# A change to a kernel

A Trainium2 kernel in Tile for eight cores. Each change is traced through the code before it is run; then its result is given, and at the end why.

## The reference

~~~python
import math
import jax
import jax.numpy as jnp
from jax import lax
import numpy as np
D_MODEL = 1024
BATCH = 1
SEQ = 256
DEPTH = 1
D_MIX = D_MODEL
CONV_WIDTH = D_MIX // 2
CONV_GROUPS = 8
CONV_K = 3
GLA_WIDTH = D_MIX - CONV_WIDTH
GLA_HEADS = 4
GLA_DV = GLA_WIDTH // GLA_HEADS
GLA_DK = GLA_DV // 2
GLA_RANK = 16
GLA_NORMALIZER = 16.0
GLA_CHUNK = 64
N_EXPERTS = 32
TOP_K = 4
D_FF = D_MODEL
SWIGLU_LIMIT = 7.0
SWIGLU_ALPHA = 1.702
MOE_BLOCK = 256
RMS_EPS = 1e-5
D_IN = 3 * CONV_WIDTH + 2 * GLA_HEADS * GLA_DK + 2 * GLA_WIDTH + GLA_RANK
kernel_name = "hybrid_conv_gla_moe_block"
def rmsnorm(x, g):
    xf = x.astype(jnp.float32)
    y = xf * lax.rsqrt(jnp.mean(xf * xf, axis=-1, keepdims=True) + RMS_EPS)
    return (y * g.astype(jnp.float32)).astype(x.dtype)
def gla_chunked(q, k, v, log_a):
    bsz, nh, s, dk = q.shape
    dv = v.shape[-1]
    n = s // GLA_CHUNK
    q = q.reshape(bsz, nh, n, GLA_CHUNK, dk)
    k = k.reshape(bsz, nh, n, GLA_CHUNK, dk)
    v = v.reshape(bsz, nh, n, GLA_CHUNK, dv)
    b = jnp.cumsum(log_a.reshape(bsz, nh, n, GLA_CHUNK, dk), axis=3)
    b_last = b[..., -1:, :]
    q_dec = q * jnp.exp(b)
    k_dec = k * jnp.exp(-b)
    mask = jnp.tril(jnp.ones((GLA_CHUNK, GLA_CHUNK), dtype=bool))
    scores = jnp.where(mask, jnp.einsum('bhncd,bhnjd->bhncj', q_dec, k_dec), 0.0)
    o_intra = jnp.einsum('bhncj,bhnjv->bhncv', scores, v)
    kv = jnp.einsum('bhncd,bhncv->bhndv', k * jnp.exp(b_last - b), v)
    decay = jnp.exp(b_last[..., 0, :])
    def step(state, inp):
        dec, kv_n = inp
        return dec[..., None] * state + kv_n, state
    init = jnp.zeros((bsz, nh, dk, dv), q.dtype)
    _, s_before = lax.scan(step, init, (jnp.moveaxis(decay, 2, 0), jnp.moveaxis(kv, 2, 0)))
    s_before = jnp.moveaxis(s_before, 0, 2)
    o_inter = jnp.einsum('bhncd,bhndv->bhncv', q_dec, s_before)
    return (o_intra + o_inter).reshape(bsz, nh, s, dv)
def hybrid_mixer(h, w_in, conv_w, w_gk_up, b_gk_up, gla_norm_g, w_out):
    bsz, s, _ = h.shape
    sizes = [CONV_WIDTH, CONV_WIDTH, CONV_WIDTH, GLA_HEADS * GLA_DK, GLA_HEADS * GLA_DK,
             GLA_WIDTH, GLA_WIDTH, GLA_RANK]
    splits = [int(v) for v in np.cumsum(sizes)[:-1]]
    proj = h @ w_in
    u_h, gate_b, gate_c, q, k, v, g_out, gk_low = jnp.split(proj, splits, axis=-1)
    u = gate_c * u_h
    u_pad = jnp.pad(u, ((0, 0), (CONV_K - 1, 0), (0, 0)))
    conv = conv_w[0] * u_pad[:, 0:s]
    for i in range(1, CONV_K):
        conv = conv + conv_w[i] * u_pad[:, i:i + s]
    y_conv = gate_b * conv
    gk = gk_low @ w_gk_up + b_gk_up
    log_a = jax.nn.log_sigmoid(gk.astype(jnp.float32)) / GLA_NORMALIZER
    def heads(t, d):
        return t.astype(jnp.float32).reshape(bsz, s, GLA_HEADS, d).transpose(0, 2, 1, 3)
    o = gla_chunked(heads(q, GLA_DK) * (GLA_DK ** -0.5), heads(k, GLA_DK),
                    heads(v, GLA_DV), heads(log_a, GLA_DK))
    o = rmsnorm(o, gla_norm_g)
    o = o.transpose(0, 2, 1, 3).reshape(bsz, s, GLA_WIDTH).astype(h.dtype)
    y_gla = o * jax.nn.silu(g_out)
    return jnp.concatenate([y_conv, y_gla], axis=-1) @ w_out
def moe(h, w_router, b_router, w_gate_up, b_gate_up, w_down, b_down):
    bsz, s, d = h.shape
    t = bsz * s
    xf = h.reshape(t, d)
    logits = (xf @ w_router + b_router).astype(jnp.float32)
    top_v, top_i = lax.top_k(logits, TOP_K)
    gates = jax.nn.softmax(top_v, axis=-1).astype(h.dtype)
    tk = t * TOP_K
    e_flat = top_i.reshape(tk).astype(jnp.int32)
    tok_flat = jnp.repeat(jnp.arange(t, dtype=jnp.int32), TOP_K)
    gate_flat = gates.reshape(tk)
    counts = jnp.zeros((N_EXPERTS,), jnp.int32).at[e_flat].add(1)
    padded = ((counts + MOE_BLOCK - 1) // MOE_BLOCK) * MOE_BLOCK
    pad_end = jnp.cumsum(padded)
    pad_start = pad_end - padded
    grp_start = jnp.cumsum(counts) - counts
    order = jnp.argsort(e_flat, stable=True)
    e_sorted = e_flat[order]
    dest = pad_start[e_sorted] + (jnp.arange(tk, dtype=jnp.int32) - grp_start[e_sorted])
    n_rows = (-(-tk // MOE_BLOCK)) * MOE_BLOCK + N_EXPERTS * MOE_BLOCK
    n_blocks = n_rows // MOE_BLOCK
    row_tok = jnp.full((n_rows,), t, jnp.int32).at[dest].set(tok_flat[order])
    row_gate = jnp.zeros((n_rows,), h.dtype).at[dest].set(gate_flat[order])
    block_expert = jnp.minimum(
        jnp.searchsorted(pad_end, jnp.arange(n_blocks, dtype=jnp.int32) * MOE_BLOCK, side='right'),
        N_EXPERTS - 1).astype(jnp.int32)
    x_pad = jnp.concatenate([xf, jnp.zeros((1, d), xf.dtype)], axis=0)
    x_blocks = x_pad[row_tok].reshape(n_blocks, MOE_BLOCK, d)
    def expert_block(args):
        xb, eid = args
        gu = xb @ w_gate_up[eid] + b_gate_up[eid]
        gate = jnp.minimum(gu[:, :D_FF], SWIGLU_LIMIT)
        up = jnp.clip(gu[:, D_FF:], -SWIGLU_LIMIT, SWIGLU_LIMIT)
        glu = gate * jax.nn.sigmoid(gate * SWIGLU_ALPHA)
        return ((up + 1.0) * glu) @ w_down[eid] + b_down[eid]
    out = lax.map(expert_block, (x_blocks, block_expert)).reshape(n_rows, d)
    y = jnp.zeros((t + 1, d), h.dtype).at[row_tok].add(out * row_gate[:, None])[:t]
    return y.reshape(bsz, s, d)
def setup_float32(seed: int = 0) -> dict:
    key = jax.random.key(0)
    ks = jax.random.split(key, 17)
    f32 = jnp.float32
    def nrm(k, shape, scale):
        return jax.random.normal(k, shape, f32) * scale
    return {
        "x": nrm(ks[0], (BATCH, SEQ, D_MODEL), 1.0),
        "norm_mix_g": 1.0 + nrm(ks[1], (DEPTH, D_MODEL), 0.02),
        "w_in": nrm(ks[2], (DEPTH, D_MODEL, D_IN), D_MODEL ** -0.5),
        "conv_w": nrm(ks[3], (DEPTH, CONV_K, CONV_WIDTH), CONV_K ** -0.5),
        "w_gk_up": nrm(ks[4], (DEPTH, GLA_RANK, GLA_HEADS * GLA_DK), GLA_RANK ** -0.5),
        "b_gk_up": nrm(ks[5], (DEPTH, GLA_HEADS * GLA_DK), 0.1),
        "gla_norm_g": 1.0 + nrm(ks[6], (DEPTH, GLA_DV), 0.02),
        "w_out": nrm(ks[7], (DEPTH, D_MIX, D_MODEL), D_MIX ** -0.5),
        "norm_ffn_g": 1.0 + nrm(ks[8], (DEPTH, D_MODEL), 0.02),
        "w_router": nrm(ks[9], (DEPTH, D_MODEL, N_EXPERTS), D_MODEL ** -0.5),
        "b_router": nrm(ks[10], (DEPTH, N_EXPERTS), 0.01),
        "w_gate_up": nrm(ks[11], (DEPTH, N_EXPERTS, D_MODEL, 2 * D_FF), D_MODEL ** -0.5),
        "b_gate_up": nrm(ks[12], (DEPTH, N_EXPERTS, 2 * D_FF), 0.02),
        "w_down": nrm(ks[13], (DEPTH, N_EXPERTS, D_FF, D_MODEL), D_FF ** -0.5),
        "b_down": nrm(ks[14], (DEPTH, N_EXPERTS, D_MODEL), 0.02),
        "norm_final_g": 1.0 + nrm(ks[15], (D_MODEL,), 0.02),
    }
def reference_float32(x, norm_mix_g, w_in, conv_w, w_gk_up, b_gk_up, gla_norm_g, w_out,
              norm_ffn_g, w_router, b_router, w_gate_up, b_gate_up, w_down, b_down,
              norm_final_g):
    for l in range(DEPTH):
        h = rmsnorm(x, norm_mix_g[l])
        x = x + hybrid_mixer(h, w_in[l], conv_w[l], w_gk_up[l], b_gk_up[l],
                             gla_norm_g[l], w_out[l])
        h = rmsnorm(x, norm_ffn_g[l])
        x = x + moe(h, w_router[l], b_router[l], w_gate_up[l], b_gate_up[l],
                    w_down[l], b_down[l])
    return rmsnorm(x, norm_final_g)
_drawn_inputs = setup_float32
def setup_float32(seed=0):
    import zlib
    import numpy as np
    out = dict(_drawn_inputs(seed))
    spreads = {}
    factors = {'gla_norm_g': 3.248,
     'b_router': 2.917,
     'b_gate_up': 6.225,
     'b_down': 7.204,
     'norm_final_g': 2.868}
    for name, (base, spread) in spreads.items():
        noise = np.random.default_rng([zlib.crc32(name.encode()), seed]).standard_normal(out[name].shape)
        drawn = base * np.exp(spread * noise) if base else spread * noise
        out[name] = jnp.asarray(drawn.astype(out[name].dtype))
    for name, factor in factors.items():
        out[name] = (out[name] * factor).astype(out[name].dtype)
    return out
def setup_inputs():
    return {k: jnp.asarray(v).astype(jnp.bfloat16) for k, v in setup_float32(0).items()}
def reference(**inputs):
    out = reference_float32(**{k: v.astype(jnp.float32) for k, v in inputs.items()})
    return jax.tree.map(lambda v: v.astype(jnp.bfloat16), out)
~~~

## The kernel

This version passes the check below. Lines that stand in the diff are not repeated here, as marked.

~~~python
# ... lines 1 to 5 stand in the diff
ALU = mybir.AluOpType
ACT = mybir.ActivationFunctionType
AX = mybir.AxisListType
EPS = 1e-5
GROUPS = [list(range(8))]
C = 64
def input_shard_spec():
    r8 = ("core_a", "core_b", "hbm")
    return {
        "conv_w": (None, None, r8),
        "w_gk_up": (None, None, ("core_a", "core_b")),
        "b_gk_up": (None, ("core_a", "core_b")),
        "gla_norm_g": (None, "hbm"),
        "w_gate_up": (None, r8, None, None),
        "b_gate_up": (None, r8, None),
        "w_down": (None, r8, None, None),
        "b_down": (None, r8, None),
    }
def kernel(tc, ins, outs):
# ... lines 25 to 30 stand in the diff
    x_d = ins["x"][0]
    out_d = outs[0][0]
    def dep(a, b):
# ... lines 34 to 70 stand in the diff
        xown = T("xown", [32, 1024], BF)
# ... lines 72 to 88 stand in the diff
            d = nc.sync.dma_start(out=out, in_=in_)
            if len(stream) >= 3:
                dep(d, stream[-3])
# ... lines 92 to 122 stand in the diff
        mc16 = T("mc16", [128, 128])
        G.tensor_scalar(mc16[:], mc[:], 1.0 / 16, None, ALU.mult)
        ms16 = T("ms16", [128, 128])
        G.affine_select(out=ms16[:], in_=ones_f[:], pattern=[[-1, 128]], compare_op=ALU.is_gt, fill=0.0, base=0, channel_multiplier=1)
# ... lines 127 to 133 stand in the diff
        io_s = T("io_s", [128, C])
        G.iota(io_s[:], pattern=[[1, C]], base=0, channel_multiplier=0, allow_small_or_imprecise_dtypes=True)
        ek_f = T("ek_f", [128, 16])
        V.tensor_reduce(ek_f[:], ident_f[:].rearrange("k (r m) -> k m r", r=8), axis=AX.X, op=ALU.add)
        ej = T("ej", [128, 2, 32], BF)
# ... lines 139 to 178 stand in the diff
                PE.matmul(p[0:m, :], wi[:, dt, c0:c0 + m], hT[:, dt, :], start=dt == 0, stop=dt == 7)
            return p
# ... lines 181 to 187 stand in the diff
        for j in range(2):
            PE.matmul(gg_ps[:, j, :], gkl[0:17, j * 128:(j + 1) * 128], wup[:], start=True, stop=True)
        la_a = T("la_a", [128, 2, 64])
        S.activation(la_a[:], gg_ps[:], ACT.Abs)
        la_m = T("la_m", [128, 2, 64])
        V.tensor_scalar(la_m[:], gg_ps[:], 0.0, None, ALU.min)
        S.activation(la_a[:], la_a[:], ACT.Exp, scale=-1.0)
        S.activation(la_a[:], la_a[:], ACT.Ln, bias=1.0)
        la = T("la", [128, 2, 128])
# ... lines 197 to 252 stand in the diff
            intra.append(PE.matmul(o_ps[:, j * 128:(j + 1) * 128], vt[:, j, :], sT[:, j, :], start=j == 0, stop=False, skip_group_check=True))
# ... lines 254 to 288 stand in the diff
                p = ps([128, 512])
# ... lines 290 to 296 stand in the diff
                cc.wait_inc(sem, inc, acquire=[dst])
            def ag(dst, src, sem):
# ... lines 299 to 305 stand in the diff
                cs = slice(h * 512, (h + 1) * 512)
                PE.matmul(p[:], ident[0:32, 0:32], xown[:, cs], start=True, stop=False)
                for j in range(2):
                    PE.matmul(p[:], ej[:, j, :], rx[:, j, cs], start=False, stop=j == 1)
                S.activation(junk[0:32, cs], p[:], ACT.Square, accum_out=ss2[:, h:h + 1])
                V.tensor_copy(x1[:, cs], p[:])
            r2 = T("r2", [32, 1])
            V.tensor_tensor(r2[:], ss2[:, 0:1], ss2[:, 1:2], ALU.add)
            V.tensor_scalar(r2[:], r2[:], 1.0 / 1024, EPS, ALU.mult, ALU.add)
            G.tensor_tensor(r2[:], r2[:], mhalf[:], ALU.pow)
            hx = T("hx", [32, 1056], BF)
            wrg = T("wrg", [128, 8, 32])
            for dt in range(8):
                G.tensor_scalar(wrg[:, dt, :], wr_b[:, dt, :], vecT[:, 8 + dt:9 + dt], None, ALU.mult)
            x1t_ps = ps([128, 8, 32])
            for dt in range(8):
                PE.transpose(x1t_ps[:, dt, :], x1[:, dt * 128:(dt + 1) * 128], ident_f[0:32, 0:32])
            x1t = T("x1t", [128, 8, 32])
            S.copy(x1t[:], x1t_ps[:])
            V.scalar_tensor_tensor(hx[:, 0:1024], x1[:], r2[:], gffb[:], ALU.mult, ALU.mult)
            lg_ps = ps([32, 32])
            for dt in range(8):
                PE.matmul(lg_ps[:], x1t[:, dt, :], wrg[:, dt, :], start=dt == 0, stop=dt == 7)
            lg = T("lg", [32, 32])
            V.scalar_tensor_tensor(lg[:], lg_ps[:], r2[:], brb[:], ALU.mult, ALU.add)
            mx, mi = T("mx", [32, 8]), T("mi", [32, 8], U32)
            V.max(mx[:], lg[:])
            V.max_index(mi[:], mx[:], lg[:])
            mif = T("mif", [32, 4])
            V.tensor_copy(mif[:], mi[:, 0:4])
            nm = T("nm", [32, 1])
            V.tensor_scalar(nm[:], mx[:, 0:1], -1.0, None, ALU.mult)
            ex, es = T("ex", [32, 4]), T("es", [32, 1])
            S.activation(ex[:], mx[:, 0:4], ACT.Exp, bias=nm[:], accum_out=es[:])
            V.reciprocal(es[:], es[:])
            V.tensor_scalar(ex[:], ex[:], es[:], None, ALU.mult)
            eq = T("eq", [32, 4, 32])
            V.tensor_tensor(eq[:], io_s[0:32, 0:32].unsqueeze(1).to_broadcast([32, 4, 32]), mif[:].unsqueeze(2).to_broadcast([32, 4, 32]), ALU.is_equal)
            V.tensor_tensor(eq[:], eq[:], ex[:].unsqueeze(2).to_broadcast([32, 4, 32]), ALU.mult)
            gsum = T("gsum", [32, 32])
            V.tensor_reduce(gsum[:], eq[:].rearrange("p k e -> p e k"), axis=AX.X, op=ALU.add)
            V.tensor_copy(hx[:, 1024:1056], gsum[:])
            ag(hall[:], hx[:], cc.sems[1])
            gf = T("gf", [128, 2, 4])
            V.tensor_copy(gf[:], hall[:, :, bass.ds(1024 + 4 * pid_v, 4)])
            mk = T("mk", [128, 2, 4], BF)
# ... lines 352 to 358 stand in the diff
            V.tensor_tensor(po[:], po[:], pos_ps[:], ALU.add)
            sel = T("sel", [128, 2, 4, C], BF)
            selg = T("selg", [128, 2, 4, C], BF)
            for j in range(2):
# ... lines 363 to 376 stand in the diff
                for j in range(2):
                    PE.transpose(p[:, st, j * 128:(j + 1) * 128], selg[:, j, 2 * st:2 * st + 2].rearrange("p e s -> p (e s)"), ident[:])
            V.tensor_copy(selT[:], p[:])
# ... lines 380 to 385 stand in the diff
                    PE.matmul(o, bgu[:, ft * 128:(ft + 1) * 128], ind[:, e, :], start=ft % 8 == 0, stop=False, skip_group_check=True)
# ... lines 387 to 393 stand in the diff
                V.tensor_scalar(um, up[:], 7.0, -7.0, ALU.min, ALU.max)
                V.scalar_tensor_tensor(um, um, 1.0, gm, ALU.add, ALU.mult)
# ... lines 396 to 402 stand in the diff
                do = wk.tile([128, 2, 256], BF, name="do")
                for st in range(2):
                    p = ps([128, 256])
                    for h in range(2):
                        e = 2 * st + h
# ... lines 408 to 414 stand in the diff
                    p = ps([128, 256])
                    for st in range(2):
                        PE.matmul(p[:], selT[:, st, j * 128:(j + 1) * 128], do[:, st, :], start=st == 0, stop=st == 1)
# ... lines 418 to 432 stand in the diff
~~~

## The check

Each version is built for the chip and then run in the instruction-level simulator with its race detector on. The run must end, and the outputs must be finite and agree with the reference within bounds. A version can fail by a data race, a semaphore race, a deadlock, NaN or inf, wrong values, a read of memory that it has not written, or a refusal by the build. The simulator fills memory that was never written with NaN and refuses most reads of bytes that still belong to an earlier tile. Tile gives a tile its slot at its first write; tiles of one tag take their slots in the order in which the code first writes them, while other ready work may be reordered; a deadlock over slots is found when the kernel is built. The race detector takes semaphore waits and drains, with what follows from them, as order. Queue order serves between TensorE's matmuls and transposes, except in the row-tile case below; on another engine it does not order a compute instruction's write after an earlier compute instruction's read, whatever the distance. It also counts as data races, when nothing orders them, two engines on one PSUM bank and 32-partition quadrant, reads included; two matmuls from different row tiles of one tiling mode into one bank and quadrant; and two Pool instructions in which different Q7 cores both read or both write the same 16 partitions, the cores being counted from each operand's start partition. A wait on an engine's compute instruction covers its earlier compute instructions. Most reads of SBUF or PSUM bytes last written under another tensor's name are refused, padding included.

## Change 1, to the kernel above

~~~diff
--- before.py
+++ after.py
@@ -1,5 +1,6 @@
 from concourse import mybir
 import concourse.bass as bass
+FH = mybir.dt.float16
 BF = mybir.dt.bfloat16
 F32 = mybir.dt.float32
 U32 = mybir.dt.uint32
@@ -25,6 +26,7 @@
     nc = tc.nc
     V, S, PE, G = nc.vector, nc.scalar, nc.tensor, nc.gpsimd
     pid = nc.sync.partition_id()
+    pid_a = nc.scalar.partition_id()
     pid_v = nc.vector.partition_id()
     head = pid // 2
     other = pid + 1 - 2 * (pid % 2)
@@ -34,37 +36,51 @@
         tc.add_manual_dep(a.ins, b.ins.name, mybir.DependencyInfo(mybir.DependencyClass.Sync, mybir.DependencyReason.DATA), reason="pace")
     def order(a, b):
         tc.add_manual_dep(a.ins, b.ins.name, mybir.DependencyInfo(mybir.DependencyClass.NoSync, mybir.DependencyReason.DATA), reason="order")
-    with tc.sbuf_pool(name="sb", bufs=1) as sb, tc.sbuf_pool(name="wgu", bufs=7) as wgup, \
+    with tc.sbuf_pool(name="sb", bufs=1) as sb, tc.sbuf_pool(name="wgu", bufs=28) as wgup, \
          tc.sbuf_pool(name="wk", bufs=2) as wk, tc.psum_pool(name="ps", bufs=8) as psp:
         def T(name, shape, dt=F32, tag=None):
             return sb.tile(shape, dt, name=name, tag=tag or name)
         def ps(shape, dt=F32):
             return psp.tile(shape, dt, name="ps", tag="ps")
+        S.preload_act_table_set("natural_log_exp_and_others")
+        ones_b = T("ones_b", [128, 512], BF)
+        V.memset(ones_b[:], 1.0)
+        ones_f = T("ones_f", [128, 128])
+        G.memset(ones_f[:], 1.0)
+        ident_f = T("ident_f", [128, 128])
+        G.affine_select(out=ident_f[:], in_=ones_f[:], pattern=[[-1, 128]], compare_op=ALU.is_equal, fill=0.0, base=0, channel_multiplier=1)
+        identh = T("identh", [128, 128], FH)
+        V.tensor_copy(identh[:], ident_f[:])
+        ident = T("ident", [128, 128], BF)
+        V.tensor_copy(ident[:], ident_f[:])
+        epst = T("epst", [128, 1])
+        V.memset(epst[:], EPS)
         x_sb = T("x_sb", [128, 2, 1024], BF, "s0")
-        for j in range(2):
-            nc.sync.dma_start(out=x_sb[:, j, :], in_=x_d[j * 128:(j + 1) * 128, :])
-        vec = T("vec", [32, 128], BF)
-        V.memset(vec[:], 0.0)
-        S.dma_start(out=vec[0:8, :], in_=ins["norm_mix_g"][0].rearrange("(a p) -> a p", p=128))
-        S.dma_start(out=vec[8:16, :], in_=ins["norm_ffn_g"][0].rearrange("(a p) -> a p", p=128))
-        S.dma_start(out=vec[16:19, 0:64], in_=ins["conv_w"][0])
-        S.dma_start(out=vec[19:20, 64:128], in_=ins["gla_norm_g"][:, :])
-        wup_b = T("wup_b", [17, 64], BF)
-        S.dma_start(out=wup_b[0:16, :], in_=ins["w_gk_up"][0])
-        S.dma_start(out=wup_b[16:17, :], in_=ins["b_gk_up"][:, :])
+        vecA = T("vecA", [8, 128], BF)
+        nc.sync.dma_start(out=x_sb[:, 0, :], in_=x_d[0:128, :])
+        S.dma_start(out=x_sb[:, 1, :], in_=x_d[128:256, :])
+        S.dma_start(out=vecA[:], in_=ins["norm_mix_g"][0].rearrange("(a p) -> a p", p=128))
         wi = T("wi", [128, 8, 528], BF, "s2")
         wv = ins["w_in"][0].rearrange("(a p) c -> p a c", p=128)
-        def ldw(dst, n, off):
-            return nc.sync.dma_start(out=wi[:, :, dst:dst + n], in_=wv[:, :, bass.ds(off, n)])
-        nc.sync.dma_start(out=wi[:, :, 512:528], in_=wv[:, :, 3072:3088])
-        ldw(192, 64, 1792 + 64 * head)
-        ldw(64, 64, 1536 + 64 * head)
-        ldw(256, 64, 2048 + 64 * other)
-        ldw(320, 64, 2048 + 64 * pid)
-        ldw(448, 64, 2560 + 64 * pid)
-        ldw(0, 64, 64 * pid)
-        ldw(384, 64, 1024 + 64 * pid)
-        ldw(128, 64, 512 + 64 * pid)
+        def ldw(eng, dst, n, off):
+            return eng.dma_start(out=wi[:, :, dst:dst + n], in_=wv[:, :, off if isinstance(off, slice) else bass.ds(off, n)])
+        ldw(S, 512, 16, slice(3072, 3088))
+        ldw(nc.sync, 192, 64, 1792 + 64 * head)
+        ldw(nc.sync, 256, 64, 2048 + 64 * other)
+        ldw(nc.sync, 320, 64, 2048 + 64 * pid)
+        ldw(S, 64, 64, 1536 + 64 * (pid_a // 2))
+        ldw(S, 0, 64, 64 * pid_a)
+        ldw(nc.sync, 128, 64, 512 + 64 * pid)
+        ldw(nc.sync, 384, 64, 1024 + 64 * pid)
+        ldw(nc.sync, 448, 64, 2560 + 64 * pid)
+        wup_b = T("wup_b", [17, 64], BF)
+        G.dma_start(out=wup_b[0:16, :], in_=ins["w_gk_up"][0])
+        G.dma_start(out=wup_b[16:17, :], in_=ins["b_gk_up"][:, :])
+        vecB = T("vecB", [32, 128], BF)
+        G.memset(vecB[:], 0.0)
+        G.dma_start(out=vecB[0:8, :], in_=ins["norm_ffn_g"][0].rearrange("(a p) -> a p", p=128))
+        G.dma_start(out=vecB[16:19, 0:64], in_=ins["conv_w"][0])
+        G.dma_start(out=vecB[19:20, 64:128], in_=ins["gla_norm_g"][:, :])
         wo = T("wo", [128, 1024], BF)
         nc.sync.dma_start(out=wo[0:64, :], in_=ins["w_out"][0][bass.ds(64 * pid, 64), :])
         nc.sync.dma_start(out=wo[64:128, :], in_=ins["w_out"][0][bass.ds(512 + 64 * pid, 64), :])
@@ -72,17 +88,17 @@
         nc.sync.dma_start(out=xown[0:16, :], in_=x_d[bass.ds(16 * pid, 16), :])
         nc.sync.dma_start(out=xown[16:32, :], in_=x_d[bass.ds(128 + 16 * pid, 16), :])
         wr_b = T("wr_b", [128, 8, 32], BF)
-        S.dma_start(out=wr_b[:], in_=ins["w_router"][0].rearrange("(a p) c -> p a c", p=128))
+        nc.sync.dma_start(out=wr_b[:], in_=ins["w_router"][0].rearrange("(a p) c -> p a c", p=128))
         brb = T("brb", [32, 32], BF)
-        S.dma_start(out=brb[:], in_=ins["b_router"][:, :].to_broadcast([32, 32]))
         gffb = T("gffb", [32, 1024], BF, "s4")
-        S.dma_start(out=gffb[:], in_=ins["norm_ffn_g"][:, :].to_broadcast([32, 1024]))
         bgu = T("bgu", [128, 2048], BF)
         G.memset(bgu[:], 0.0)
-        S.dma_start(out=bgu[0:4, :], in_=ins["b_gate_up"][0])
         bd = T("bd", [128, 1024], BF)
         G.memset(bd[:], 0.0)
-        S.dma_start(out=bd[0:4, :], in_=ins["b_down"][0])
+        G.dma_start(out=brb[:], in_=ins["b_router"][:, :].to_broadcast([32, 32]))
+        G.dma_start(out=gffb[:], in_=ins["norm_ffn_g"][:, :].to_broadcast([32, 1024]))
+        G.dma_start(out=bgu[0:4, :], in_=ins["b_gate_up"][0])
+        G.dma_start(out=bd[0:4, :], in_=ins["b_down"][0])
         wgu, wd = [], []
         stream = []
         def wload(out, in_):
@@ -92,31 +108,20 @@
             stream.append(d)
         for e in range(4):
             src = ins["w_gate_up"][0, e].rearrange("(a p) c -> p a c", p=128)
-            hv = []
-            for h in range(2):
-                t = wgup.tile([128, 4, 2048], BF, name="wt", tag="wt")
-                for dt in range(4):
-                    wload(t[:, dt, :], src[:, 4 * h + dt, :])
-                hv.append(t)
-            wgu.append(hv)
+            wgu.append([])
+            for dt in range(8):
+                t = wgup.tile([128, 2048], BF, name="wt", tag="wt")
+                wload(t[:], src[:, dt, :])
+                wgu[e].append(t)
         for c in range(4):
-            t = wgup.tile([128, 4, 8, 256], BF, name="wt", tag="wt")
+            wd.append([])
             for e in range(4):
                 src = ins["w_down"][0, e].rearrange("(a p) c -> p a c", p=128)
-                wload(t[:, e], src[:, :, c * 256:(c + 1) * 256])
-            wd.append(t)
-        ones_f = T("ones_f", [128, 128])
-        V.memset(ones_f[:], 1.0)
-        ones_b = T("ones_b", [128, 128], BF)
-        V.memset(ones_b[:], 1.0)
+                t = wgup.tile([128, 8, 256], BF, name="wt", tag="wt")
+                wload(t[:], src[:, :, c * 256:(c + 1) * 256])
+                wd[c].append(t)
         mhalf = T("mhalf", [32, 1])
         V.memset(mhalf[:], -0.5)
-        epst = T("epst", [128, 1])
-        V.memset(epst[:], EPS)
-        ident_f = T("ident_f", [128, 128])
-        G.affine_select(out=ident_f[:], in_=ones_f[:], pattern=[[-1, 128]], compare_op=ALU.is_equal, fill=0.0, base=0, channel_multiplier=1)
-        ident = T("ident", [128, 128], BF)
-        V.tensor_copy(ident[:], ident_f[:])
         mc = T("mc", [128, 128])
         G.affine_select(out=mc[:], in_=ones_f[:], pattern=[[1, 128]], compare_op=ALU.is_ge, fill=0.0, base=0, channel_multiplier=-1)
         G.memset(mc[0:64, 64:128], 0.0)
@@ -127,7 +132,7 @@
         G.memset(ms16[64:128, 0:64], 0.0)
         G.tensor_scalar(ms16[:], ms16[:], 1.0 / 16, None, ALU.mult)
         lp = T("lp", [128, 128], BF)
-        G.affine_select(out=lp[:], in_=ones_b[:], pattern=[[1, 128]], compare_op=ALU.is_gt, fill=0.0, base=0, channel_multiplier=-1)
+        G.affine_select(out=lp[:], in_=ones_b[:, 0:128], pattern=[[1, 128]], compare_op=ALU.is_gt, fill=0.0, base=0, channel_multiplier=-1)
         ind = T("ind", [128, 4, C], BF)
         G.memset(ind[:], 1.0)
         G.affine_select(out=ind[:], in_=ind[:], pattern=[[-1, 4], [0, C]], compare_op=ALU.is_equal, fill=0.0, base=0, channel_multiplier=1)
@@ -139,40 +144,50 @@
         G.memset(ej[:], 0.0)
         for j in range(2):
             V.tensor_copy(ej[:, j, 16 * j:16 * j + 16], ek_f[:])
+        def warm(n, after=None):
+            t = ps([128, 512])
+            for _ in range(n):
+                m = PE.matmul(t[:], ones_b[:, 0:128], ones_b[:], start=True, stop=True)
+                if after is not None:
+                    order(m, after)
+                after = m
+            return after
+        wm = warm(20)
         ss = T("ss", [128, 2])
         junk = T("junk", [128, 1024], BF)
         junk2 = T("junk2", [128, 1024], BF, "s3")
         S.activation(junk[:], x_sb[:, 0, :], ACT.Square, accum_out=ss[:, 0:1])
         V.scalar_tensor_tensor(junk2[:], x_sb[:, 1, :], 1.0, x_sb[:, 1, :], ALU.mult, ALU.mult, accum_out=ss[:, 1:2])
         rstd = T("rstd", [128, 2])
+        xn = T("xn", [128, 2, 1024], FH, "s1b")
         S.activation(rstd[:], ss[:], ACT.Ln, scale=1.0 / 1024, bias=epst[:])
         S.activation(rstd[:], rstd[:], ACT.Exp, scale=-0.5)
-        rb_ps = ps([128, 256])
-        diag = T("diag", [128, 2, 128])
-        for j in range(2):
-            V.tensor_scalar(diag[:, j, :], ident_f[:], rstd[:, j:j + 1], None, ALU.mult)
-            PE.matmul(rb_ps[:, j * 128:(j + 1) * 128], ones_f[:], diag[:, j, :], start=True, stop=True)
-        rb = T("rb", [128, 256])
-        S.copy(rb[:], rb_ps[:])
+        for j in range(2):
+            V.tensor_scalar(xn[:, j, :], x_sb[:, j, :], rstd[:, j:j + 1], None, ALU.mult)
+        va_ps = ps([128, 8], BF)
+        PE.transpose(va_ps[:], vecA[:], ident[0:8, 0:8])
+        gmix = T("gmix", [128, 8])
+        V.tensor_copy(gmix[:], va_ps[:])
+        hT = T("hT", [128, 8, 256], FH, "s1")
+        last = None
+        for q in range(4):
+            xt_ps = ps([128, 2, 256], FH)
+            for k in range(2):
+                dt = 2 * q + k
+                for j in range(2):
+                    last = PE.transpose(xt_ps[:, k, j * 128:(j + 1) * 128], xn[:, j, dt * 128:(dt + 1) * 128], identh[:])
+                if k == 0:
+                    V.tensor_scalar(hT[:, dt, :], xt_ps[:, k, :], gmix[:, dt:dt + 1], None, ALU.mult)
+                else:
+                    S.activation(hT[:, dt, :], xt_ps[:, k, :], ACT.Copy, scale=gmix[:, dt:dt + 1])
         vec_ps = ps([128, 32], BF)
-        PE.transpose(vec_ps[:], vec[:], ident[0:32, 0:32])
+        PE.transpose(vec_ps[:], vecB[:], ident[0:32, 0:32])
         vecT = T("vecT", [128, 32])
         V.tensor_copy(vecT[:], vec_ps[:])
         mxw = T("mxw", [128, 12, 256], F32, "mx")
         mxn = iter(range(12))
         def M():
             return mxw[:, next(mxn), :]
-        hT = T("hT", [128, 8, 256], BF, "s1")
-        for half in range(2):
-            xt_ps = ps([128, 4, 256], BF)
-            for q in range(4):
-                dt = half * 4 + q
-                for j in range(2):
-                    PE.transpose(xt_ps[:, q, j * 128:(j + 1) * 128], x_sb[:, j, dt * 128:(dt + 1) * 128], ident[:])
-                if half == 0:
-                    V.tensor_scalar(hT[:, dt, :], xt_ps[:, q, :], vecT[:, dt:dt + 1], None, ALU.mult)
-                else:
-                    S.activation(hT[:, dt, :], xt_ps[:, q, :], ACT.Copy, scale=vecT[:, dt:dt + 1])
         def proj(c0, m):
             p = ps([128, 256])
             for dt in range(8):
@@ -181,7 +196,7 @@
         gk_ps = proj(512, 16)
         gkl = T("gkl", [32, 256])
         V.memset(gkl[:], 1.0)
-        V.tensor_tensor(gkl[0:16, :], gk_ps[0:16, :], rb[0:16, :], ALU.mult)
+        V.tensor_copy(gkl[0:16, :], gk_ps[0:16, :])
         wup = T("wup", [17, 64])
         V.tensor_copy(wup[:], wup_b[:])
         gg_ps = ps([128, 2, 64])
@@ -197,56 +212,52 @@
         G.memset(la[:], 0.0)
         V.tensor_tensor(la[:, :, 64:128], la_m[:], la_a[:], ALU.subtract)
         kt = T("kt", [128, 2, 64])
-        vt = T("vt", [128, 2, 128], BF)
+        vt = T("vt", [128, 2, 128])
         for j in range(2):
             p = ps([128, 192])
             for dt in range(8):
                 PE.matmul(p[:], hT[:, dt, j * 128:(j + 1) * 128], wi[:, dt, 192:384], start=dt == 0, stop=dt == 7)
-            S.activation(kt[:, j, :], p[:, 0:64], ACT.Copy, scale=rstd[:, j:j + 1])
-            S.activation(vt[:, j, :], p[:, 64:192], ACT.Copy, scale=rstd[:, j:j + 1])
-        e1, e2, e3 = M(), M(), M()
-        for c0, e in ((0, e1), (128, e2), (384, e3)):
-            p = proj(c0, 128)
-            V.tensor_tensor(e, p[:], rb[:], ALU.mult)
+            S.copy(kt[:, j, :], p[:, 0:64])
+            V.tensor_copy(vt[:, j, :], p[:, 64:192])
         bT_ps = ps([128, 256])
         br_ps = ps([128, 2, 64])
         for j in range(2):
             PE.matmul(bT_ps[:, j * 128:(j + 1) * 128], la[:, j, :], mc16[:], start=True, stop=True)
             PE.matmul(br_ps[:, j, :], ms16[:], la[:, j, 64:128], start=True, stop=True)
         eb, enb, er = M(), M(), T("er", [128, 2, 64])
+        S.activation(er[:], br_ps[:], ACT.Exp)
         S.activation(eb, bT_ps[:], ACT.Exp)
         S.activation(enb, bT_ps[:], ACT.Exp, scale=-1.0)
-        S.activation(er[:], br_ps[:], ACT.Exp)
-        qd, kd = T("qd", [128, 256], BF), T("kd", [128, 256], BF)
-        G.memset(qd[:], 0.0)
-        G.memset(kd[:], 0.0)
-        V.scalar_tensor_tensor(qd[64:128, :], e1[64:128, :], 0.125, eb[64:128, :], ALU.mult, ALU.mult)
-        V.tensor_tensor(kd[64:128, :], e2[64:128, :], enb[64:128, :], ALU.mult)
-        kx = T("kx", [128, 2, 2, 128], BF)
+        kx = T("kx", [128, 2, 2, 128], F32, "hx")
         G.memset(kx[:], 0.0)
         for c in range(2):
             r = slice(64 * c, 64 * c + 64)
-            V.tensor_tensor(kx[r, :, c, 64:128], kt[r], er[r], ALU.mult)
-        sT = T("sT", [128, 2, 128], BF)
+            G.tensor_tensor(kx[r, :, c, 64:128], kt[r], er[r], ALU.mult)
+        p1 = proj(0, 128)
+        p2 = proj(128, 128)
+        hi, lo = slice(64, 128), slice(0, 64)
+        qd, kd = T("qd", [128, 256], F32, "selg"), T("kd", [128, 256], F32, "sel")
+        G.memset(qd[:], 0.0)
+        G.memset(kd[:], 0.0)
+        V.scalar_tensor_tensor(qd[hi, :], p1[hi, :], 0.125, eb[hi, :], ALU.mult, ALU.mult)
+        V.tensor_tensor(kd[hi, :], p2[hi, :], enb[hi, :], ALU.mult)
+        kv_ps = [ps([128, 128]) for _ in range(3)]
+        for n in range(3):
+            PE.matmul(kv_ps[n][:], kx[:, n // 2, n % 2, :], vt[:, n // 2, :], start=True, stop=True)
+        sT = T("sT", [128, 2, 128], F32, "selT")
         for j in range(2):
             p = ps([128, 128])
             cs = slice(j * 128, (j + 1) * 128)
             PE.matmul(p[:], kd[:, cs], qd[:, cs], start=True, stop=True)
             V.tensor_tensor(sT[:, j, :], p[:], mc[:], ALU.mult)
-        st_f = None
-        st_b = []
+        st = []
         for n in range(3):
-            p = ps([128, 128])
-            PE.matmul(p[:], kx[:, n // 2, n % 2, :], vt[:, n // 2, :], start=True, stop=True)
             f = T(f"st_f{n}", [128, 128])
             if n == 0:
-                V.tensor_copy(f[:], p[:])
+                S.copy(f[:], kv_ps[n][:])
             else:
-                V.scalar_tensor_tensor(f[:], st_f[:], eb[:, 64 * n + 63:64 * n + 64], p[:], ALU.mult, ALU.add)
-            b = T(f"st_b{n}", [128, 128], BF)
-            G.tensor_copy(b[:], f[:])
-            st_f = f
-            st_b.append(b)
+                V.scalar_tensor_tensor(f[:], st[-1][:], eb[:, 64 * n + 63:64 * n + 64], kv_ps[n][:], ALU.mult, ALU.add)
+            st.append(f)
         o_ps = ps([128, 256])
         intra = []
         for j in range(2):
@@ -254,35 +265,36 @@
         order(intra[1], intra[0])
         for n in range(1, 4):
             cs = slice(64 * n, 64 * n + 64)
-            order(PE.matmul(o_ps[:, cs], st_b[n - 1][:], qd[:, cs], start=False, stop=True, skip_group_check=True), intra[n // 2])
+            order(PE.matmul(o_ps[:, cs], st[n - 1][:], qd[:, cs], start=False, stop=True, skip_group_check=True), intra[n // 2])
         o2 = T("o2", [128, 256], BF)
         S.activation(o2[:], o_ps[:], ACT.Square)
         so_ps = ps([128, 256])
-        PE.matmul(so_ps[:], ones_b[:], o2[:], start=True, stop=True)
+        PE.matmul(so_ps[:], ones_b[:, 0:128], o2[:], start=True, stop=True)
         ro = M()
-        S.activation(ro, so_ps[:], ACT.Ln, scale=1.0 / 128, bias=epst[:])
-        S.activation(ro, ro, ACT.Exp, scale=-0.5)
-        hi = slice(64, 128)
+        S.activation(ro[hi], so_ps[hi, :], ACT.Ln, scale=1.0 / 128, bias=epst[hi])
+        S.activation(ro[hi], ro[hi], ACT.Exp, scale=-0.5)
+        p3 = proj(384, 128)
         gs, gd = M(), M()
-        S.activation(gd[hi], e3[hi], ACT.Exp, scale=-1.0)
-        V.tensor_scalar(gd[hi], gd[hi], 1.0, None, ALU.add)
-        V.reciprocal(gd[hi], gd[hi])
-        V.scalar_tensor_tensor(gs[hi], e3[hi], vecT[hi, 19:20], gd[hi], ALU.mult, ALU.mult)
-        yT = T("yT", [128, 256], BF)
-        V.tensor_tensor(gs[hi], gs[hi], ro[hi], ALU.mult)
-        V.tensor_tensor(yT[hi], o_ps[hi], gs[hi], ALU.mult)
-        lo = slice(0, 64)
-        uc, cv = T("uc", [64, 258]), M()[0:64, :]
+        V.tensor_scalar(gd[hi], p3[hi, :], -1.0, 80.0, ALU.mult, ALU.min)
+        S.activation(gd[hi], gd[hi], ACT.Exp)
+        S.activation(gd[hi], gd[hi], ACT.Ln, bias=1.0)
+        S.activation(gd[hi], gd[hi], ACT.Exp, scale=-1.0)
+        V.scalar_tensor_tensor(gs[hi], p3[hi, :], vecT[hi, 19:20], gd[hi], ALU.mult, ALU.mult)
+        yT = T("yT", [128, 256], FH)
+        V.tensor_tensor(gs[hi], gs[hi], o_ps[hi, :], ALU.mult)
+        V.tensor_tensor(yT[hi], gs[hi], ro[hi], ALU.mult)
+        uc, cv, ug = T("uc", [64, 258]), M()[0:64, :], M()[0:64, :]
         G.memset(uc[:, 0:2], 0.0)
-        G.tensor_tensor(uc[:, 2:258], e1[lo], e3[lo], ALU.mult)
+        S.copy(ug, p1[lo, :])
+        V.tensor_tensor(uc[:, 2:258], ug, p3[lo, :], ALU.mult)
         G.tensor_scalar(cv, uc[:, 0:256], vecT[lo, 16:17], None, ALU.mult)
         V.scalar_tensor_tensor(cv, uc[:, 1:257], vecT[lo, 17:18], cv, ALU.mult, ALU.add)
         V.scalar_tensor_tensor(cv, uc[:, 2:258], vecT[lo, 18:19], cv, ALU.mult, ALU.add)
-        V.tensor_tensor(yT[lo], cv, e2[lo], ALU.mult)
-        px = T("px", [128, 2, 1024], BF, "s0")
-        rx = T("rx", [128, 2, 1024], BF)
+        V.tensor_tensor(yT[lo], cv, p2[lo, :], ALU.mult)
+        px = T("px", [128, 2, 1024], FH, "s0")
+        rx = T("rx", [128, 2, 1024], FH)
         hall = T("hall", [128, 2, 1056], BF)
-        oall = T("oall", [128, 2, 1024], BF)
+        oall = T("oall", [128, 2, 1026], BF)
         ry = [T(f"ry{c}", [128, 2, 256], BF) for c in range(4)]
         for j in range(2):
             for h in range(2):
@@ -290,7 +302,7 @@
                 cs = slice(h * 512, (h + 1) * 512)
                 PE.matmul(p[:], yT[:, j * 128:(j + 1) * 128], wo[:, cs], start=True, stop=True)
                 (V.tensor_copy if h else S.copy)(px[:, j, cs], p[:])
-        cc_cm = tc.collective(replica_groups=GROUPS, shared_outs=[rx[:], hall[:], oall[:]] + [r[:] for r in ry], sems=7)
+        cc_cm = tc.collective(replica_groups=GROUPS, shared_outs=[rx[:], hall[:], oall[:]] + [r[:] for r in ry], sems=10)
         with cc_cm as cc:
             def a2a(dst, src, sem):
                 inc = cc.remote_dma_broadcast_einops(dst, src, remote_sem=sem, rearrange="R (S p) j f -> S (R p) j f")
@@ -299,7 +311,7 @@
                 inc = cc.remote_dma_broadcast_einops(dst, src, remote_sem=sem, repeat="R (j p) f -> S (R p) j f", sizes={"j": 2})
                 cc.wait_inc(sem, inc, acquire=[dst])
             a2a(rx[:], px[:], cc.sems[0])
-            x1 = T("x1", [32, 1024])
+            x1 = T("x1", [32, 1024], F32, "s1b")
             ss2 = T("ss2", [32, 2])
             for h in range(2):
                 p = ps([32, 512])
@@ -352,7 +364,7 @@
             V.tensor_scalar(mk[:], gf[:], 0.0, None, ALU.is_gt)
             pos_ps = ps([128, 2, 4])
             PE.matmul(pos_ps[:, 0, :], lp[:], mk[:, 0, :], start=True, stop=True)
-            PE.matmul(pos_ps[:, 1, :], ones_b[:], mk[:, 0, :], start=True, stop=False)
+            PE.matmul(pos_ps[:, 1, :], ones_b[:, 0:128], mk[:, 0, :], start=True, stop=False)
             PE.matmul(pos_ps[:, 1, :], lp[:], mk[:, 1, :], start=False, stop=True)
             po = T("po", [128, 2, 4])
             V.tensor_scalar(po[:], mk[:], -1000.0, 1000.0, ALU.mult, ALU.add)
@@ -363,14 +375,7 @@
                 V.tensor_tensor(sel[:, j], po[:, j].unsqueeze(2).to_broadcast([128, 4, C]), io_s[:].unsqueeze(1).to_broadcast([128, 4, C]), ALU.is_equal)
             for j in range(2):
                 G.tensor_tensor(selg[:, j], sel[:, j], gf[:, j].unsqueeze(2).to_broadcast([128, 4, C]), ALU.mult)
-            xg = T("xg", [128, 8, 256], BF, "s0")
-            for q in range(4):
-                p = ps([128, 2, 256])
-                for k in range(2):
-                    dt = 2 * q + k
-                    for j in range(2):
-                        PE.matmul(p[:, k, :], hall[:, j, dt * 128:(dt + 1) * 128], sel[:, j].rearrange("p e s -> p (e s)"), start=j == 0, stop=j == 1)
-                (V.tensor_copy if q % 2 else S.copy)(xg[:, 2 * q:2 * q + 2, :], p[:])
+            xg = T("xg", [128, 4, 8, C], BF, "s0")
             selT = T("selT", [128, 2, 256], BF)
             p = ps([128, 2, 256], BF)
             for st in range(2):
@@ -380,6 +385,11 @@
             mow = T("mow", [128, 2, 3, 8, C], F32, "mx")
             acts = T("acts", [128, 4, 8, C], BF, "s2")
             for e in range(4):
+                p = ps([128, 8, C])
+                for dt in range(8):
+                    for j in range(2):
+                        PE.matmul(p[:, dt, :], hall[:, j, dt * 128:(dt + 1) * 128], sel[:, j, e, :], start=j == 0, stop=j == 1)
+                (V.tensor_copy if e % 2 else S.copy)(xg[:, e], p[:])
                 gp, up = ps([128, 8, C]), ps([128, 8, C])
                 for ft in range(16):
                     o = (gp if ft < 8 else up)[:, ft % 8, :]
@@ -387,7 +397,7 @@
                 for dt in range(8):
                     for ft in range(16):
                         o = (gp if ft < 8 else up)[:, ft % 8, :]
-                        PE.matmul(o, wgu[e][dt // 4][:, dt % 4, ft * 128:(ft + 1) * 128], xg[:, dt, e * C:(e + 1) * C], start=False, stop=dt == 7, skip_group_check=True)
+                        PE.matmul(o, wgu[e][dt][:, ft * 128:(ft + 1) * 128], xg[:, e, dt, :], start=False, stop=dt == 7, skip_group_check=True)
                 gm, sg, um = (mow[:, e % 2, i] for i in range(3))
                 V.tensor_scalar(gm, gp[:], 7.0, None, ALU.min)
                 S.activation(sg, gm, ACT.Sigmoid, scale=1.702)
@@ -396,7 +406,8 @@
                 V.tensor_tensor(acts[:, e], um, sg, ALU.mult)
             gfin = T("gfin", [32, 1024], BF, "s4")
             G.dma_start(out=gfin[:], in_=ins["norm_final_g"][:].unsqueeze(0).to_broadcast([32, 1024]))
-            x2 = T("x2", [32, 1024], F32, "s1")
+            r3 = T("r3", [32, 1])
+            res = T("res", [128, 2, 1024], BF, "s1")
             ss3 = T("ss3", [32, 4])
             for c in range(4):
                 cs = slice(c * 256, (c + 1) * 256)
@@ -408,7 +419,7 @@
                         o = p[64 * h:64 * h + 64, :]
                         PE.matmul(o, ind[:, e, :], bd[:, cs], start=True, stop=False, skip_group_check=True)
                         for ft in range(8):
-                            PE.matmul(o, acts[:, e, ft, :], wd[c][:, e, ft, :], start=False, stop=ft == 7, skip_group_check=True)
+                            PE.matmul(o, acts[:, e, ft, :], wd[c][e][:, ft, :], start=False, stop=ft == 7, skip_group_check=True)
                     (V.tensor_copy if st else S.copy)(do[:, st, :], p[:])
                 py = wk.tile([128, 2, 256], BF, name="py")
                 for j in range(2):
@@ -418,15 +429,21 @@
                     (V.tensor_copy if j else S.copy)(py[:, j, :], p[:])
                 a2a(ry[c][:], py[:], cc.sems[2 + c])
                 p = ps([32, 256])
+                PE.matmul(p[:], ident_f[0:32, 0:32], x1[:, cs], start=True, stop=False)
                 for j in range(2):
-                    PE.matmul(p[:], ej[:, j, :], ry[c][:, j, :], start=j == 0, stop=j == 1)
-                V.tensor_tensor(x2[:, cs], p[:], x1[:, cs], ALU.add)
-                S.activation(junk[0:32, cs], x2[:, cs], ACT.Square, accum_out=ss3[:, c:c + 1])
-            r3 = T("r3", [32, 1])
-            V.tensor_reduce(r3[:], ss3[:], axis=AX.X, op=ALU.add)
-            V.tensor_scalar(r3[:], r3[:], 1.0 / 1024, EPS, ALU.mult, ALU.add)
-            G.tensor_tensor(r3[:], r3[:], mhalf[:], ALU.pow)
-            of = T("of", [32, 1024], BF, "s3")
-            V.scalar_tensor_tensor(of[:], x2[:], r3[:], gfin[:], ALU.mult, ALU.mult)
-            ag(oall[:], of[:], cc.sems[6])
-        nc.sync.dma_start(out=out_d.rearrange("(j q) d -> q j d", q=128), in_=oall[:])
+                    PE.matmul(p[:], ej[:, j, :], ry[c][:, j, :], start=False, stop=j == 1)
+                S.activation(junk[0:32, cs], p[:], ACT.Square, accum_out=ss3[:, c:c + 1])
+                of = wk.tile([32, 258], BF, name="of")
+                V.tensor_tensor(of[:, 0:256], p[:], gfin[:, cs], ALU.mult)
+                w = 256
+                if c == 2:
+                    V.tensor_reduce(r3[:], ss3[:, 0:3], axis=AX.X, op=ALU.add)
+                    V.tensor_scalar(r3[:], r3[:], 1.0 / 1024, EPS, ALU.mult, ALU.add)
+                if c == 3:
+                    V.scalar_tensor_tensor(r3[:], ss3[:, 3:4], 1.0 / 1024, r3[:], ALU.mult, ALU.add)
+                    G.tensor_tensor(of[:, 256:258].bitcast(F32), r3[:], mhalf[:], ALU.pow)
+                    w = 258
+                ag(oall[:, :, c * 256:c * 256 + w], of[:, 0:w], cc.sems[6 + c])
+        for j in range(2):
+            V.tensor_scalar(res[:, j, :], oall[:, j, 0:1024], oall[:, j, 1024:1026].bitcast(F32), None, ALU.mult)
+            nc.sync.dma_start(out=out_d[j * 128:(j + 1) * 128, :], in_=res[:, j, :])
~~~

### Trace

1. Hunks in order.
 - Header: `FH` is added; `pid_a` is read on the scalar engine.
 - Set-up: `wgu` becomes 28 slots; the ACT table is preloaded; `ones_b` becomes 512 columns; `identh` is added. `vec` splits into `vecA` [8,128] and `vecB` [32,128], and loads spread over sync, scalar and gpsimd queues.
 - Weights: 4 KiB tiles, `wgu[e][dt]` and `wd[c][e]`.
 - Front: warm-up matmuls; `xn` (tag s1b), `gmix`, fp16 `hT` (s1); `rb` and `diag` go.
 - Mixer: fp32 `vt`, `kx` (tag hx), `qd` (selg), `kd` (sel), `sT` (selT), `st`; `p1`, `p2`, `p3` are read straight from PSUM; fp16 `yT`, `px`, `rx`.
 - Collective: 10 semaphores, `oall` [128,2,1026], `x1` under s1b.
 - Experts: `xg` is [128,4,8,C], gathered per expert.
 - Tail: `x1` enters by matmul, `of` is sent in chunks, the row scale follows in columns 1024:1026, and `res` takes s1.

2. Weight pool. A tile [128,2048] bf16 is 4096 B per partition, and so is [128,8,256]. 28 × 4096 = 114688 B, equal to the former 7 × 16384 B. Of 48 tiles, numbers 0 to 27 fit at once. Tile 28 (e=3, dt=4) reuses the slot of tile 0 (e=0, dt=0), tile 32 (`wd[0][0]`) that of tile 4, and tile 47 that of tile 19 (e=2, dt=3). Each awaited release is a gate/up matmul that needs no tile beyond its own expert, so no cycle arises. Indices `wgu[e][dt]` and `wd[c][e][:, ft, :]` match the shapes.

3. Front end. `x_sb` rows are scaled by `rstd` into `xn` and transposed through `identh`; input, identity and PSUM output are all fp16. `xt_ps` is 2×256×2 = 1024 B, inside a bank. Gain `gmix[:, dt]` is the transpose of `vecA`, whose eight rows are norm_mix_g. Dropping `rb` is therefore matched, because `hT` already carries `rstd`; `kt`, `vt`, `gkl`, `p1`, `p2` and `p3` lose the factor consistently.

4. Split of the vector table: does each column of `vecT` keep its meaning? The writes are `G.memset(vecB[:], 0.0)`, then `vecB[0:8, :]` from norm_ffn_g, `vecB[16:19, 0:64]` from conv_w and `vecB[19:20, 64:128]` from gla_norm_g. The former `vec` held norm_mix_g in rows 0:8 and norm_ffn_g in 8:16. Hence `vecT` columns 0..7 are now norm_ffn_g, 8..15 are zero, and 16..19 are unchanged. Readers of 16, 17, 18 (`cv`) and 19 (`gs`) agree.

5. The remaining reader is `G.tensor_scalar(wrg[:, dt, :], wr_b[:, dt, :], vecT[:, 8 + dt:9 + dt], None, ALU.mult)`. It stands between the hunk that ends at the `x1` loop and the one that starts at `mk`, so it is unchanged. Trips: dt=0 reads column 8, dt=4 column 12, dt=7 column 15. Source rows 8 to 15 of `vecB` are touched only by the memset. All eight factors are 0, so the whole of `wrg` is 0. Does a later line restore the gain? `PE.matmul(lg_ps[:], x1t[:, dt, :], wrg[:, dt, :], ...)` is the use, and `x1t` is a plain transpose of `x1`. Thus `lg_ps` is 0.

6. Consequence. `lg = lg_ps * r2 + brb` reduces to `b_router`, identical for every token. The reference routes by `xf @ w_router + b_router`, with logits of order 1 against a bias near 0.03. Here all 256 tokens choose the same four experts with nearly equal gates. `sel` compares positions with `io_s`, which holds 0..63, so each chosen expert takes 64 tokens and drops 192. The MoE term, enlarged by b_down times 7.204, differs strongly for nearly every row. Values remain finite: the maximum, softmax and one-hot are defined for such logits, and unmatched positions give zeros.

7. PSUM in the mixer. `p1`, `p2`, `kv_ps` ×3, two score tiles and `o_ps` fill eight slots. `so_ps` and `p3` need releases, which can come from `sT` and `st` without awaiting `p3`. New vector reads take one PSUM tensor each: `ug` is copied to SBUF before `uc = ug * p3`, and `gs * o_ps` has `gs` in SBUF. GpSimd's new products read `kt` and `er`, both SBUF.

8. Pool cores. `G.tensor_tensor(kx[r, :, c, 64:128], ...)` at c=1 starts at partition 64, so core 0 writes 64..79, while the full memsets of `kx`, `qd` and `kd` use core 4 there. The `kx` memset overlaps the product and is a tracked dependency. Is a memset of `qd` or `kd` ordered with the c=1 product? They are other tensors, and no printed line shows a wait between them; what Tile inserts for this is not printed. `cv` is safe: its wait follows `p3`, which PE runs after the `kv_ps` matmuls that consumed `kx`. This stays a possible race, not a shown one.

9. Shared tags. `xn` is last read by the transposes before `x1`; `kx` before `hx`; `qd`, `kd` and `sT` before `selg`, `sel` and `selT`; `hT` before `res`. Each successor is fully written before it is read.

10. Gate. `gd` is exp(min(-p3, 80)), then ln(1+·), then exp(-·): this is sigmoid, with exp(80) about 5.5e34, inside fp32. No infinity arises.

11. Tail. Semaphore indices are 0, 1, 2..5 and 6..9, ten in all. Trip c=0 sends columns 0:256, c=2 sends 512:768, and c=3 sends 768:1026. `r3` holds sum(0..2)/1024 + EPS, then adds column 3, then goes to power -0.5 into `of[:, 256:258]` as one fp32 at byte 512. In `oall` it lands at byte 2052·j + 2048, a multiple of 4 for both j. The final product restores the row norm, so this part computes the right thing.

12. Mixed bf16/fp16 matmul operands (`wi` with `hT`, `wo` with `yT`, `ej` with `rx`): the Trainium skill does not say they are refused, and no printed line decides it.

13. Weighing. The zero router weights hold on every schedule and follow wholly from printed lines: columns 8..15 of `vecT` are read where the new `vecB` has only zeros. The Pool question in step 8 is merely possible. The expected outcome is a run that ends with finite outputs that miss the reference because of constant routing.

Verdict before the run: it gives wrong values (chance of passing: 3 in 100).

### Result

The version gave wrong values.

~~~text
AssertionError: relative error 2.913985e-01 > 2e-2
assert 0.29139853644597685 < 0.02
~~~

## Trying a fix

Step 5 found this fault: the relative error 0.29139853644597685, against the bound 2e-2, fits `wrg` being zero because `vecT[:, 8 + dt:9 + dt]` reads the empty rows 8 to 15 of `vecB`. The repair reads norm_ffn_g in columns 0 to 7.

~~~diff
--- before.py
+++ after.py
@@ -329,5 +329,5 @@
             wrg = T("wrg", [128, 8, 32])
             for dt in range(8):
-                G.tensor_scalar(wrg[:, dt, :], wr_b[:, dt, :], vecT[:, 8 + dt:9 + dt], None, ALU.mult)
+                G.tensor_scalar(wrg[:, dt, :], wr_b[:, dt, :], vecT[:, dt:dt + 1], None, ALU.mult)
             x1t_ps = ps([128, 8, 32])
             for dt in range(8):
~~~

For dt = 0 to 7 the router weights now take columns 0 to 7, which hold norm_ffn_g, so the logits depend on the token again. No tile, wait or byte is added. The remaining risk is a smaller numeric error that 0.29 hid, or an expert that now exceeds its 64 positions; the run already ended without a race report. Chance of passing: 93 in 100.

The patched version produced NaN or inf.

~~~text
concourse.bass_interp.WorkerFailure: Worker process crashed during simulation: 4 (exit code 1)
Worker 4 raised bass_rust.NonfiniteError: of_1547 has 1 nan elements, 0.012112403100775194%
~~~

### A second try, on top of the first

The zero router weights were a true fault and are gone: the run now stops at another one, which depends on the routed values. One NaN in `of_1547` on worker 4 is 1/(32·258) = 0.0121124 per cent, so the count is over bf16 elements. Change 1 writes fp32 `r3` to the power -0.5 through `of[:, 256:258].bitcast(F32)`, and `ag` sends `of[:, 0:w]` as bf16. The low 16 bits of a finite fp32 can have eight set exponent bits, which is a bf16 NaN; that is the likely element. This repair sends numbers finite in bf16: one column the rounded scale, the next its remainder. Their fp32 sum keeps far more precision than one bf16 column. No other printed line bitcasts. `rstd`, last read for `xn`, can hold the sum.

~~~diff
--- before.py
+++ after.py
@@ -442,8 +442,11 @@
                 if c == 3:
                     V.scalar_tensor_tensor(r3[:], ss3[:, 3:4], 1.0 / 1024, r3[:], ALU.mult, ALU.add)
-                    G.tensor_tensor(of[:, 256:258].bitcast(F32), r3[:], mhalf[:], ALU.pow)
+                    G.tensor_tensor(r3[:], r3[:], mhalf[:], ALU.pow)
+                    V.tensor_copy(of[:, 256:257], r3[:])
+                    V.tensor_tensor(of[:, 257:258], r3[:], of[:, 256:257], ALU.subtract)
                     w = 258
                 ag(oall[:, :, c * 256:c * 256 + w], of[:, 0:w], cc.sems[6 + c])
         for j in range(2):
-            V.tensor_scalar(res[:, j, :], oall[:, j, 0:1024], oall[:, j, 1024:1026].bitcast(F32), None, ALU.mult)
+            V.tensor_tensor(rstd[:, j:j + 1], oall[:, j, 1024:1025], oall[:, j, 1025:1026], ALU.add)
+            V.tensor_scalar(res[:, j, :], oall[:, j, 0:1024], rstd[:, j:j + 1], None, ALU.mult)
             nc.sync.dma_start(out=out_d[j * 128:(j + 1) * 128, :], in_=res[:, j, :])
~~~

Both sent columns are now ordinary finite bf16 numbers, and their sum is within about one part in 65536 of the scale, far inside 2e-2. The message keeps its 258 columns, no tile is added, and the new reads and writes are of tracked tiles. What remains is a numeric miss in the mixer or the routing, which neither run has shown. Chance of passing: 88 in 100.

The patched version passed the check.

The pass confirms both repairs together, in the simulator; the patched version was not run on a chip. The patch cures the router fault and keeps finite bf16 numbers in the sent columns, giving up the exact fp32 scale. "No other printed line bitcasts" is false: the receiving line has `oall[:, j, 1024:1026].bitcast(F32)`, and the patch mends it. "which is a bf16 NaN" also needs a nonzero low fraction; with zero it is inf.

## Why change 1 failed

The rule for the first fault comes from the code: writer and reader of a packed table must use the same columns. Before the change, `S.dma_start(out=vec[8:16, :], ...)` put norm_ffn_g where the router line reads it. A chip would compute the same zero `lg_ps`, and so logits equal to the bias, since this is plain arithmetic with no timing in it; not run there.

The second rule comes from the message: the simulator judged `of` by the dtype in which it is read, here the bf16 of the sent `of[:, 0:w]`, so an fp32 number stored in two bf16 elements and sent as bf16 has to be finite in each half read as bf16. An ordinary fp32 scale gives no such promise for its low half. Before the change no scale was packed into bf16 columns: `of[:]` held 1024 finished bf16 values per row. The message names `of` but not the column; the pass after only the sending and receiving of the scale were changed bears out that the NaN lay there. The refusal is about how the bytes are read, and by itself it does not show a wrong scale: the second patch meets the simulator's finiteness check, and no run shows that a chip, which would have to carry the two halves unchanged, needed it.

The trace in hindsight. The forecast of wrong values was right. Step 5 decided it, with the zero columns found in step 4; step 6 carried them to finite, wrong outputs. Step 7 holds: `p1`, `p2`, three `kv_ps`, two score tiles and `o_ps` are eight tiles of the one tag `ps`, whose pool has `bufs=8`, so together they can fill it, and `so_ps` and `p3` can take slots that the readers of the score and `kv_ps` tiles release.

Step 11 checked the offset and alignment of the packed scale but not its two halves as bf16. The first version did not stop there, yet with the router mended the next run did: the check depends on the values that happen to be packed.

The doubts of step 8 (Pool cores) and step 12 (mixed bf16 and fp16 operands) stopped neither the first version nor the patched version, which keeps those lines. Step 8 rested on dependencies that are not printed; the simulator's silence does not settle them for the chip.

To carry over. When a change splits or repacks a shared constant table, list every reader of its columns, those in lines outside the diff included, and check that each column read is still written with the value meant. When it packs a number into elements of a narrower dtype and they are read or sent as that dtype, check each part as a value of that dtype too.
